# A change to a kernel

A Trainium2 kernel in Tile for eight cores. Each change is traced through the code before it is run; then its result is given, and at the end why.

## The inputs

From the reference program:

~~~python
D_MODEL = 1024
BATCH = 1
SEQ = 2048
DEPTH = 1
CHUNK = 64
Q_BLOCK = 128
MLA_WIDTH = D_MODEL // 2
MLA_V_DIM = 64
MLA_HEADS = MLA_WIDTH // MLA_V_DIM
MLA_QK_NOPE = 64
MLA_QK_ROPE = 32
MLA_Q_RANK = D_MODEL // 4
MLA_KV_RANK = D_MODEL // 8
ROPE_THETA = 10000.0
GDN_WIDTH = D_MODEL // 4
GDN_HEAD_DIM = 64
GDN_HEADS = GDN_WIDTH // GDN_HEAD_DIM
GDN_CONV = 4
POOL_WIDTH = D_MODEL - MLA_WIDTH - GDN_WIDTH
POOL_WINDOWS = (2, 4, 8, 16)
POOL_GROUPS = 4
POOL_GROUP_DIM = POOL_WIDTH // POOL_GROUPS
MIX_WIDTH = MLA_WIDTH + GDN_WIDTH + POOL_WIDTH
IN_SIZES = (MLA_Q_RANK, MLA_KV_RANK, MLA_QK_ROPE, GDN_WIDTH, GDN_WIDTH, GDN_WIDTH, GDN_WIDTH, GDN_HEADS, GDN_HEADS, POOL_WIDTH)
IN_PROJ_DIM = sum(IN_SIZES)
N_GROUPS = 4
EXPERTS_PER_GROUP = 8
N_EXPERTS = N_GROUPS * EXPERTS_PER_GROUP
TOP_K = 2
EXPERT_FF = D_MODEL // 4
MOE_BLOCK = 128
DEEPNORM_ALPHA = (2 * DEPTH) ** 0.25
DEEPNORM_BETA = (8 * DEPTH) ** -0.25
LN_EPS = 1e-5
RMS_EPS = 1e-6
F32 = jnp.float32
~~~

The reference program's inputs, by name, type and shape, before any split over the cores:

~~~text
x: bfloat16 [1, 2048, 1024]
c: bfloat16 [1, 1024]
w_in: bfloat16 [1, 1024, 1704]
mla_q_norm: bfloat16 [1, 256]
mla_kv_norm: bfloat16 [1, 128]
mla_w_uq: bfloat16 [1, 256, 768]
mla_w_ukv: bfloat16 [1, 128, 1024]
gdn_conv: bfloat16 [1, 4, 768]
gdn_a_log: bfloat16 [1, 4]
gdn_dt_bias: bfloat16 [1, 4]
gdn_out_norm: bfloat16 [1, 64]
pool_w: bfloat16 [1, 4, 64, 64]
pool_scale: bfloat16 [1, 256]
w_out: bfloat16 [1, 1024, 1024]
w_mod: bfloat16 [1, 1024, 6144]
b_mod: bfloat16 [1, 6144]
ln1_g: bfloat16 [1, 1024]
ln1_b: bfloat16 [1, 1024]
ln2_g: bfloat16 [1, 1024]
ln2_b: bfloat16 [1, 1024]
router_w_group: bfloat16 [1, 1024, 4]
router_b_group: bfloat16 [1, 4]
router_w_expert: bfloat16 [1, 1024, 32]
router_b_expert: bfloat16 [1, 32]
moe_w_gate: bfloat16 [1, 32, 1024, 256]
moe_w_up: bfloat16 [1, 32, 1024, 256]
moe_w_down: bfloat16 [1, 32, 256, 1024]
~~~

## The kernel

This version passes the check below. Parts that the changes do not touch are left out, as marked.

~~~python
import contextlib
import ml_dtypes
import numpy as np
from concourse import mybir
import concourse.bass as bass
from concourse.kernels.custom_comms import mesh
F32 = mybir.dt.float32
BF = mybir.dt.bfloat16
FR = mybir.dt.float32r
I32 = mybir.dt.int32
U32 = mybir.dt.uint32
ALU = mybir.AluOpType
AF = mybir.ActivationFunctionType
AX = mybir.AxisListType
# ... lines 15 to 21 left out
def consts():
# ... lines 23 to 41 left out
    c128 = np.zeros((128, 10, 128), np.float32)
# ... lines 43 to 48 left out
    c128[:, 5] = -1.0 * (same16 & (p[None, :] < p[:, None]))
    c128[:, 6] = -1.0 * (same & ~same16 & (p[None, :] < p[:, None]))
    c128[:, 7] = p[:, None] < p[None, :]
    c128[:, 8] = 1.0
    c128[:, 9] = p[None, :]
    cbf = np.zeros((128, 12, 128), np.float32)
    cbf[:, 0:10] = c128
# ... lines 56 to 59 left out
def kernel(tc, ins, outs):
    nc = tc.nc
    V, S, P, SY, T = nc.vector, nc.scalar, nc.gpsimd, nc.sync, nc.tensor
    pid = nc.partition_id()
    rope_np, icnt_np, flag_np, cbf_np = consts()
# ... lines 65 to 76 stand in the diff
        if DUMP is None:
            return
        d = nc.dram_tensor("dbg_" + name, list(ap.shape), ap.dtype)
        DUMP[name] = "dbg_" + name
        SY.dma_start(out=d[tuple(slice(None) for _ in ap.shape)], in_=ap)
    class Scope:
        holes = [[0, ARENA]]
        count = 0
        def __enter__(self):
            Scope.count += 1
            self.tags, self.mine, self.uid = {}, [], Scope.count
            return self
        def __exit__(self, *exc):
            for o, n in self.mine:
                Scope.holes.append([o, o + n])
            merged = []
            for lo, hi in sorted(Scope.holes):
                if merged and merged[-1][1] == lo:
                    merged[-1][1] = hi
                else:
                    merged.append([lo, hi])
            Scope.holes[:] = merged
        def reserve(self, key, shape, dt, bufs=1):
            if key not in self.tags:
                n = int(np.prod(shape[1:])) * {F32: 4, FR: 4, I32: 4, U32: 4, BF: 2}[dt]
                n = (n + 31) // 32 * 32 * bufs
                fit = [x for x in Scope.holes if x[1] - x[0] >= n]
                if not fit:
                    raise MemoryError("%s: %d bytes, holes %r" % (key, n, Scope.holes))
                hole = min(fit, key=lambda x: x[1] - x[0])
                self.tags[key] = hole[0]
                self.mine.append((hole[0], n))
                hole[0] += n
        def tile(self, shape, dt, tag=None, bufs=1, name=None):
            key = tag or name
            self.reserve(key, shape, dt, bufs)
            return arena.tile(list(shape), dt, tag="%s_%d" % (key, self.uid), bufs=bufs, name=name or tag, offset=self.tags[key])
    Scope.holes = [[0, ARENA]]
    with tc.sbuf_pool(name="arena", bufs=1, reuse_waits="tile") as arena, Scope() as pers:
        cur = [None, None]
        def ps(tag, shape=(128, 512), dt=F32):
            return cur[0].tile(list(shape), dt, tag=tag, bufs=cur[1][tag], name=tag)
        @contextlib.contextmanager
        def psum(name, b):
            with tc.psum_pool(name=name, bufs=1, reuse_waits="tile") as p_:
                cur[:] = [p_, b]
                yield
        identb = pers.tile([128, 128], BF, name="identb")
        identr = pers.tile([128, 128], FR, name="identr")
        c128 = pers.tile([128, 10, 128], F32, name="c128")
        xo = pers.tile([128, 2, 1024], BF, name="xo")
        concat = pers.tile([128, 8, 256], BF, name="concat")
        every2 = pers.tile([128, 8, 4], F32, name="every2")
        part_d = nc.dram_tensor("part", [2048, 1024], BF)
# ... lines 131 to 137 stand in the diff
            S.activation(out, in_, AF.Ln, scale=scale, bias=eps[0:out.shape[0], :])
            S.activation(out, out, AF.Exp, scale=-0.5)
        mp, fb = Scope().__enter__(), Scope().__enter__()
# ... lines 141 to 179 left out
        def exchange(items):
            with tc.collective(replica_groups=G8, shared_outs=[it[0] for it in items], sems=len(items)) as cc:
                incs = []
                for i, (o_, i_, kind, pat, sizes) in enumerate(items):
                    incs.append(cc.remote_dma_broadcast_einops(o_, i_, remote_sem=cc.sems[i], sizes=sizes, **{kind: pat}))
                for i, it in enumerate(items):
                    cc.wait_inc(cc.sems[i], incs[i], acquire=[it[0]])
        with psum("psx", {"a": 4, "s": 3, "pv": 1}), tc.manual_schedule():
# ... lines 188 to 404 left out
            for a in (0, 2):
                V.tensor_tensor(QK[:, a:a + 2, :], pqs[a][:], rms[:, 0:1, :].to_broadcast([128, 2, 256]), ALU.mult)
            S.copy(qkvT[:, 2, :], pp2[:])
            S.copy(qkvT[:, 3, :], pp3[:])
            pab = [projab(0)]
            Vs = mx.tile([128, 8, 2, 64], BF, name="Vs")
            for t in range(2):
                pt = ps("a", (128, 512))
                T.matmul(pt[:], cr[:, 2, t * 128:(t + 1) * 128], wv[:], start=True, stop=True)
                S.activation(Vs[:, :, t, :], pt[:].rearrange("p (h f) -> p h f", h=8), AF.Copy, scale=rmsv[:, t:t + 1])
            AP_ = "R (S b) a f -> S (a b) R f"
            exchange([(kT[0:96], QK[:, 6:12, :], "rearrange", AP_, {"b": 16}),
                      (qT[0:96], QK[:, 0:6, :], "rearrange", AP_, {"b": 16}),
                      (Vr[:].rearrange("p r t f -> p r (t f)"), Vs[:].rearrange("p r t f -> p r (t f)"), "rearrange", "R P S F -> S P R F", None)])
            V.tensor_copy(identr[:], cbf[:, 0, :])
# ... lines 420 to 432 stand in the diff
            with nc.allow_non_contiguous_dma(reason="small column loads"):
                SY.dma_start(out=bm2[:], in_=b_mod[0][bass.ds(pid * 512 + 2048, 512)].rearrange("(t p) -> p t", p=128))
            SY.dma_start(out=tick[:], in_=Vr[0:1, 0, 0, 0:16])
            SY.dma_start(out=wm2[:], in_=w_mod[0][:, bass.ds(pid * 512 + 2048, 512)].rearrange("(k p) f -> p k f", p=128))
            for h in range(8):
                SY.dma_start(out=woutT[h * 16:(h + 1) * 16, 0:4, :], in_=w_out[h * 64:(h + 1) * 64, :].rearrange("(a b) n -> b a n", b=16))
            SY.dma_start(out=woutT[:, 4:8, :], in_=w_out[512:1024, :].rearrange("(a p) n -> p a n", p=128))
            for g in range(4):
                e = pid + g * 8
                SY.dma_start(out=wgu[:, g, :, 0:256], in_=ins["moe_w_gate"][0, bass.ds(e, 1)].rearrange("o (k p) f -> p (o k) f", p=128))
                SY.dma_start(out=wgu[:, g, :, 256:512], in_=ins["moe_w_up"][0, bass.ds(e, 1)].rearrange("o (k p) f -> p (o k) f", p=128))
            same = c128[:, 2, :]
# ... lines 445 to 447 left out
            sb = Scope().__enter__()
# ... lines 449 to 472 left out
            def robin(*gens):
                gens = list(gens)
                while gens:
                    for g_ in list(gens):
                        try:
                            v_ = next(g_)
                        except StopIteration:
                            gens.remove(g_)
                            continue
                        yield v_
# ... lines 483 to 509 left out
            def gdn_front():
# ... lines 511 to 557 left out
                pg = ps("a", (128, 4, 8))
# ... lines 559 to 603 left out
            def body(gb_):
# ... lines 605 to 613 left out
                def prep(t):
                    s = st[t]
                    tk = slice(t * 128, t * 128 + 128)
                    pk = ps("a", g4)
                    for h in range(4):
                        T.matmul(pk[:, h], kTm[:, h, tk], qkv[:, 2 + h // 2, tk], start=True, stop=True)
                    yield
                    Pm = mt(t, "Pm")
                    V.tensor_tensor(Pm[:], pk[:], D1[:, t], ALU.mult)
                    yield
                    pT_ = ps("a", g4, BF)
                    for h in range(4):
                        T.transpose(pT_[:, h], Pm[:, h], identb[:])
                    s["N1"], s["N1T"], s["nAo"], s["X1"] = mt(t, "N1"), mt(t, "N1T"), mt(t, "nAo"), mt(t, "X1")
                    V.tensor_tensor(s["N1T"][:], Pm[:], cmask(3), ALU.mult)
                    P.tensor_tensor(s["X1"][:], s["N1T"][:], cmask(0), ALU.add)
                    yield
                    V.tensor_tensor(s["N1"][:], pT_[:], cmask(5), ALU.mult)
                    V.tensor_tensor(s["nAo"][:], pT_[:], cmask(6), ALU.mult)
# ... lines 633 to 655 left out
                def solve(t):
                    s = st[t]
                    N1, N1T, nAo, X = s["N1"], s["N1T"], s["nAo"], s["X1"]
# ... lines 659 to 701 left out
            def tail(gb_):
# ... lines 703 to 722 left out
                def chunkops(n):
                    t, m = n // 2, n % 2
                    if m == 0:
                        (S.copy if t else V.tensor_copy)(Wp[:, t].rearrange("p c (h d) -> p (c h) d", h=2), UWb[:, t, :, 64:128])
                    kd2 = kdm[:, t, m, :]
                    pm_ = ps("a", (128, 2, 2, 128))
                    for c in range(2):
                        T.matmul(pm_[:, c, 1], kd2[:, c * 128:c * 128 + 128], UWb[:, t, 2 * c:2 * c + 2, 0:64], start=True, stop=True)
                    for c in range(2):
                        T.matmul(pm_[:, c, 0], identb[:], glI[:, n, c], start=True, stop=False)
                        T.matmul(pm_[:, c, 0], Wp[:, t, c], kd2[:, c * 128:c * 128 + 128], start=False, stop=True)
                    if m == 0:
                        pn_ = ps("a", (128, 2, 128))
                        for c in range(2):
                            T.matmul(pn_[:, c], identb[:], glI[:, n, c], start=True, stop=False)
                            T.matmul(pn_[:, c], kd2[:, c * 128:c * 128 + 128], Wp[:, t, c], start=False, stop=True)
                    yield
                    for o in range(2):
                        S.activation(Bc[o * 64:o * 64 + 64, n], pm_[o * 64:o * 64 + 64, :, 1, o * 64:o * 64 + 64], AF.Copy, scale=-1.0)
# ... lines 742 to 751 stand in the diff
                    p_ = px[c]
                    T.matmul(p_[:, 0:128], MT[:, 1, c], Mn[:, 0, c], start=True, stop=True)
                    T.matmul(p_[:, 128:256], Mn[:, 1, c], MT[:, 3, c], start=True, stop=True)
# ... lines 755 to 760 left out
                for c in range(2):
                    S.copy(pw_[:, c].rearrange("p a f -> p (a f)"), px[c][:, 0:384])
# ... lines 763 to 771 left out
                S.copy(tot[:, :, 0:256], px[:])
                V.tensor_tensor(tot[:, :, 256:320], pb_[:], b2_[:, :, 1].bitcast(F32), ALU.add)
                exchange([(tots[:].rearrange("p r c f -> p r (c f)"), tot[:].rearrange("p c f -> p (c f)"), "repeat", "R p f -> S p R f", None)])
                yield from robin(opieces(0), opieces(1))
# ... lines 776 to 779 left out
                for c in range(2):
                    V.tensor_scalar(concat[:, 6 + c, :], pt[:, c, :], pscale[:, c:c + 1], None, ALU.mult)
                pre = gb_.tile([128, 8, 2, 64], BF, name="pre")
# ... lines 783 to 791 stand in the diff
                    return tots[:, r, c, 128:256]
                def Br(r):
                    return tots[:, r, :, 256:320]
                p1 = ps("a", (128, 3, 2, 64))
                p2 = ps("a", (128, 2, 2, 128))
                for i, r in enumerate((1, 3, 5)):
                    for c in range(2):
                        T.matmul(p1[:, i, c], MTr(r, c), Br(r - 1)[:, c], start=True, stop=True)
                for i, r in enumerate((3, 5)):
# ... lines 801 to 805 left out
                G2 = gb_.tile([128, 2, 2, 128], BF, name="G2")
# ... lines 807 to 846 left out
                def gout(t):
# ... lines 848 to 852 left out
                    o_ = gb_.tile([128, 4, 64], F32, tag="o_", bufs=2, name="o_")
                    V.tensor_tensor(o_[:].rearrange("p h d -> p (h d)"), po_[:], O0[:, t], ALU.add)
                    os = gb_.tile([128, 4, 64], F32, tag="os", bufs=2, name="os")
                    S.activation(os[:], o_[:], AF.Square)
                    yield
                    oss = gb_.tile([128, 4], F32, tag="oss", bufs=2, name="oss")
                    V.tensor_reduce(oss[:], os[:], AX.X, ALU.add)
                    rsq(oss[:], oss[:], 1.0 / 64.0, eps6)
                    yield
                    V.tensor_tensor(o_[:], o_[:], oss[:, :, None].to_broadcast([128, 4, 64]), ALU.mult)
                    yg = gb_.tile([128, 256], BF, tag="yg", bufs=2, name="yg")
                    V.tensor_tensor(yg[:], o_[:].rearrange("p h d -> p (h d)"), zs[:, t], ALU.mult)
                    yield
                    py = ps("a", (128, 2, 128), BF)
                    for c in range(2):
                        T.transpose(py[:, c], yg[:, c * 128:c * 128 + 128], identb[:])
# ... lines 869 to 889 stand in the diff
                SY.dma_start(out=brb[:, 8:40], in_=ins["router_b_expert"][0:1, :].to_broadcast([128, 32]))
# ... lines 891 to 911 stand in the diff
                    sl = slice((q % 2) * 512, (q % 2) * 512 + 512)
                    pf = pt[:].rearrange("p a f -> p (a f)")
                    if q // 2 == 0:
                        S.activation(gt1b[:, sl], pf, AF.Copy, bias=1.0)
                    elif q // 2 == 1:
                        S.copy(B2[:, sl], pf)
                    elif q // 2 == 2:
                        V.scalar_tensor_tensor(G2[:, sl], pf, 1.0, lnr1[:, 1, sl], ALU.add, ALU.mult)
                        P.tensor_tensor(B2[:, sl], B2[:, sl], G2[:, sl], ALU.add)
                        V.scalar_tensor_tensor(G2[:, sl], pf, 1.0, lnr1[:, 0, sl], ALU.add, ALU.mult)
# ... lines 922 to 928 stand in the diff
                fb.__exit__()
                wd.append(wts.tile([128, 4, 2, 1024], BF, name="wdn"))
                for g in range(4):
                    SY.dma_start(out=wd[0][:, g, :, :], in_=ins["moe_w_down"][0, bass.ds(pid + g * 8, 1)].rearrange("o (k p) f -> p (o k) f", p=128))
                SY.dma_start(out=part_d[:, :].rearrange("(p a) (q f) -> p (a q) f", p=128, q=4), in_=zt[:, None, :].to_broadcast([128, 64, 256]))
# ... lines 934 to 937 left out
                    yield
                col = md.tile([128, 4], F32, name="col2")
                V.tensor_reduce(col[:], pt[:], AX.X, ALU.add)
# ... lines 941 to 953 stand in the diff
                        banks[t, n] = b_ = ps("a")
                        T.matmul(b_[:], idal[:, 0], xo[:, t, sl], start=True, stop=False, skip_group_check=True)
                        T.matmul(b_[:], idal[:, 1], xo[:, t, sl], start=False, stop=False, skip_group_check=True)
                        yield
                        for a in range(4, 8):
                            T.matmul(b_[:], concat[:, a, t * 128:t * 128 + 128], woutT[:, a, sl], start=False, stop=False, skip_group_check=True)
# ... lines 960 to 963 left out
            def pass1(G):
                mcol = mcols[G % 2]
                for qt in range(4 * G, 4 * G + 4):
                    ncol = (qt + 1) * 128
                    nb = (ncol + 511) // 512
# ... lines 969 to 988 left out
            def pass2(G):
                po = ps("pv")
# ... lines 991 to 1014 left out
            def attention():
# ... lines 1016 to 1019 left out
                yield from robin(second, pass1(2))
                yield from robin(pass2(2), pass1(1))
                yield from robin(pass2(1), pass1(0))
                yield from pass2(0)
# ... lines 1024 to 1029 left out
                    next(ag, None)
            for _ in ag:
                pass
            exchange([(concat[:, 0:4, :], attnT[:], "rearrange", "R (a b) S f -> S (R b) a f", {"b": 16})])
# ... lines 1034 to 1050 stand in the diff
            onesb = mo.tile([128, 128], BF, name="onesb")
            m1p = Scope().__enter__()
            h2 = m1p.tile([128, 2, 1024], F32, name="h2")
            hb = m1p.tile([128, 2, 1024], BF, name="hb")
            h2T = m1p.tile([128, 8, 256], FR, name="h2T")
            def small(name, *shape, dt=F32):
                return m1p.tile([128] + list(shape), dt, name=name)
            for i, nme in enumerate(("ln2_g", "ln2_b")):
                SY.dma_start(out=lnr2[:, i, :], in_=ins[nme][0:1, :].to_broadcast([128, 1024]))
            V.tensor_copy(vals[:, :, 0:2], thrtid[:, 16:48].rearrange("p (j v) -> p j v", v=2))
# ... lines 1061 to 1066 stand in the diff
            def stats(t, src, mv_, st):
                bs = st.tile([128, 2, 6], F32, tag="bs", bufs=2, name="bs")
                for n in range(2):
# ... lines 1070 to 1072 left out
            with tc.collective(replica_groups=G8, shared_outs=[hall_d[:, :], Wc[:]], sems=3) as cc:
                def send_hall(t):
                    return cc.remote_dma_broadcast_einops(hall_d[t * 1024:(t + 1) * 1024, :], hb[:, t, :], remote_sem=cc.sems[t], repeat="R p f -> S (R p) f")
                def h2half(t):
                    for n in range(2):
                        sl = slice(n * 512, n * 512 + 512)
                        V.scalar_tensor_tensor(h2[:, t, sl], banks[t, n][:], mv[t][:, 0:1], G2[:, sl], ALU.subtract, ALU.mult)
# ... lines 1080 to 1086 stand in the diff
                        for j in range(4):
                            k = kk * 4 + j
                            T.transpose(pt[:, j], h2[:, t, k * 128:k * 128 + 128], ident)
                        S.copy(h2T[:, kk * 4:kk * 4 + 4, t * 128:t * 128 + 128], pt[:])
                for t in range(2):
                    for n in range(2):
                        sl = slice(n * 512, n * 512 + 512)
                        for a in range(4):
                            T.matmul(banks[t, n][:], concat[:, a, t * 128:t * 128 + 128], woutT[:, a, sl], start=False, stop=a == 3, skip_group_check=True)
                pl = ps("pv", (128, 2, 40))
                lg = small("lg", 2, 40)
                gm, em = small("gm", 2, 8), small("em", 2, 8)
                gi, ei = small("gi", 2, 8, dt=U32), small("ei", 2, 8, dt=U32)
                incs = []
                for t in range(2):
                    stats(t, lambda n: banks[t, n][:], mv[t], m1p)
                    h2half(t)
                    if t == 0:
                        incs.append(send_hall(0))
# ... lines 1106 to 1111 stand in the diff
                    V.max_index(gi[:, t], gm[:, t], lg[:, t, 0:8])
                gif, og, gd = small("gif", 2), small("og", 2, 4), small("gd", 2, 4)
                gs, el, e8 = small("gs", 2), small("el", 2, 4, 8), small("e8", 2, 8)
                iota = c128[:, 9, :]
                V.tensor_copy(gif[:], gi[:, :, 0])
                V.tensor_tensor(gd[:], lg[:, :, 0:4], gm[:, :, 0:1].to_broadcast([128, 2, 4]), ALU.subtract)
                S.activation(gd[:], gd[:], AF.Exp)
                V.tensor_tensor(og[:], iota[:, None, 0:4].to_broadcast([128, 2, 4]), gif[:, :, None].to_broadcast([128, 2, 4]), ALU.is_equal)
                V.tensor_tensor(el[:], lg[:, :, 8:40].rearrange("p t (g e) -> p t g e", g=4), og[:, :, :, None].to_broadcast([128, 2, 4, 8]), ALU.mult)
                V.tensor_reduce(e8[:], el[:].rearrange("p t g e -> p t e g"), AX.X, ALU.add)
# ... lines 1122 to 1124 left out
                er, eif, wv = small("er", 2), small("eif", 2, 2), small("wv", 2, 2)
# ... lines 1126 to 1134 left out
                V.tensor_tensor(we[:], we[:], wv[:, :, :, None].to_broadcast([128, 2, 2, 8]), ALU.mult)
                V.tensor_tensor(e8[:], we[:, :, 0], we[:, :, 1], ALU.add)
                for t in range(2):
                    V.tensor_tensor(Wt[:, :, t, :], e8[:, t, :, None].to_broadcast([128, 8, 4]), og[:, t, None, :].to_broadcast([128, 8, 4]), ALU.mult)
                winc = cc.remote_dma_broadcast_einops(Wc[:].rearrange("p r t g -> p r (t g)"), Wt[:].rearrange("p r t g -> p r (t g)"), remote_sem=cc.sems[2], rearrange="R p S f -> S p R f")
                incs.append(send_hall(1))
# ... lines 1141 to 1143 left out
            for i in range(2):
                S.mul(ag1[:, i, :], lnr1[:, i, :], ALPHA)
            for t in range(2):
# ... lines 1147 to 1153 stand in the diff
            V.memset(msk[:, 16, :], 0.0)
            V.tensor_scalar(msk[:, 0:16], W16, 0.0, None, ALU.is_gt)
            pr = ps("pv", (128, 17, 4))
            T.matmul(pr[:], sutb[:], msk[:], start=True, stop=False, skip_group_check=True)
            for j in range(16):
                T.matmul(pr[:, j + 1:17, :], onesb[:], msk[:, j:j + 1, :].to_broadcast([128, 16 - j, 4]), start=False, stop=j == 15, skip_group_check=True)
            wf = small("wf", 16)
# ... lines 1161 to 1189 stand in the diff
            def indices(nb, st, p_, gidx, sidx, tokw):
                q = st.tile([128, 3, nb], F32, name="q_%d" % nb)
                V.tensor_copy(q[:, 0], p_[:, 0:nb])
                V.scalar_tensor_tensor(q[:, 1], p_[:, nb:2 * nb], 128.0, q[:, 0], ALU.mult, ALU.add)
                V.tensor_scalar(gidx[:], q[:, 1], -1.0, 0.0, ALU.add, ALU.max)
                V.tensor_scalar(q[:, 2], q[:, 0], 0.0, 8192.0, ALU.is_equal, ALU.mult)
# ... lines 1196 to 1295 stand in the diff
            exchange([(comb[t][:], part_d[t * 1024:(t + 1) * 1024, :], "rearrange", "R (S p) f -> S p R f", {"p": 128}) for t in range(2)])
            mv2 = [m3p.tile([128, 2], F32, name="mv2_%d" % t) for t in range(2)]
            py = {}
# ... lines 1299 to 1303 left out
            for t in range(2):
                t2 = m3p.tile([128, 1024], F32, tag="t2", bufs=2, name="t2")
                for n in range(2):
                    sl = slice(n * 512, n * 512 + 512)
                    V.tensor_tensor(t2[:, sl], py[t, n][:], gt2b[:, sl], ALU.mult)
                    V.tensor_tensor(t2[:, sl], t2[:, sl], x1a[:, t, sl], ALU.add)
                stats(t, lambda n: t2[:, n * 512:n * 512 + 512], mv2[t], m3p)
                for n in range(2):
                    sl = slice(n * 512, n * 512 + 512)
                    V.scalar_tensor_tensor(t2[:, sl], t2[:, sl], mv2[t][:, 0:1], lnr2[:, 0, sl], ALU.subtract, ALU.mult)
                for n in range(2):
                    sl = slice(n * 512, n * 512 + 512)
# ... lines 1316 to 1323 left out
~~~

## The check

Each version is built for the chip and then run in the instruction-level simulator with its race detector on. The run must end, and the outputs must be finite and agree with the reference within bounds. A version can fail by a data race, a semaphore race, a deadlock, NaN or inf, wrong values, a read of memory that it has not written, or a refusal by the build. The simulator fills memory that was never written with NaN and refuses most reads of bytes that still belong to an earlier tile. Tile gives a tile its slot at its first write; tiles of one tag take their slots in the order in which the code first writes them, while other ready work may be reordered; a deadlock over slots is found when the kernel is built.

## Change 1, to the kernel above

~~~diff
--- before.py
+++ after.py
@@ -65,12 +65,13 @@
     rope_d = nc.inline_tensor(rope_np, name="rope_tab")
     icnt_d = nc.inline_tensor(icnt_np, name="icnt_tab")
     flag_d = nc.inline_tensor(flag_np, name="flag_tab")
-    tok_np = np.zeros((128, 56), np.float32)
-    tok_np[:, 0:16] = 256.0 + 128.0 * np.arange(16)
+    tok_np = np.zeros((128, 76), np.float32)
+    tok_np[:, 0:15] = 128.0 + 128.0 * np.arange(15)
     tok_np[:, 16:48:2] = np.arange(128)[:, None] + 1.0
     tok_np[:, 17:48:2] = (np.arange(16) // 2 + 8 * (np.arange(16) % 2))[None, :]
-    tok_np[:, 48:52] = 256.0 * np.arange(4) + 1.0
-    tok_np[:, 52:56] = 768.0 - 256.0 * np.arange(4)
+    tok_np[:, 48:52] = np.arange(4) + 1.0
+    tok_np[:, 52:56] = 3.0 - np.arange(4)
+    tok_np[:, 56:76] = (np.arange(4)[None, :] < np.arange(5)[:, None]).reshape(20)
     tok_d = nc.inline_tensor(tok_np, name="thr_tab")
     cbf_d = nc.inline_tensor(cbf_np, name="cbf_tab")
     def dbg(name, ap):
@@ -131,7 +132,7 @@
         hall_d = nc.dram_tensor("hall", [2048, 1024], BF)
         ident = c128[:, 0, :]
         chl = pers.tile([128, 8, 2], BF, name="chl")
-        thrtid = pers.tile([128, 56], F32, name="thrtid")
+        thrtid = pers.tile([128, 76], F32, name="thrtid")
         eps6 = pers.tile([128, 1], F32, name="eps6")
         eps5 = pers.tile([128, 1], F32, name="eps5")
         def rsq(out, in_, scale, eps):
@@ -420,13 +421,13 @@
             V.tensor_copy(triu[:], cbf[:, 1, :])
             V.tensor_copy(pscale[:], pscaleb[:])
             mx.__exit__()
-            wts = Scope().__enter__()
+            wts, wo = Scope().__enter__(), Scope().__enter__()
             md = Scope().__enter__()
             ws = Scope().__enter__()
             wm2 = ws.tile([128, 8, 512], BF, name="wm2")
             bm2 = md.tile([128, 4], BF, name="bm2")
             tick = md.tile([1, 16], BF, name="tick")
-            woutT = wts.tile([128, 8, 1024], BF, name="woutT")
+            woutT = wo.tile([128, 8, 1024], BF, name="woutT")
             wgu = wts.tile([128, 4, 8, 512], BF, name="wgu")
             w_out = ins["w_out"][0]
             wd = []
@@ -742,10 +743,10 @@
                     V.tensor_tensor(MT[:, n], pm_[:, :, 0], smask, ALU.mult)
                     if m == 0:
                         V.tensor_tensor(Mn[:, t], pn_[:], smask, ALU.mult)
-                yield from chunkops(0)
-                yield from chunkops(1)
-                yield from chunkops(2)
-                yield from chunkops(3)
+                def chunks():
+                    for n in range(4):
+                        yield from chunkops(n)
+                yield from robin(chunks(), mprep())
                 Bf = Bc[:].bitcast(F32)
                 px = [ps("a", (128, 512)) for c in range(2)]
                 for c in range(2):
@@ -783,9 +784,9 @@
                 V.memset(pre[:, 0], 0.0)
                 Sb = gb_.tile([128, 4, 2, 128], BF, name="Sb")
                 V.memset(Sb[:], 0.0)
-                alloc_mo()
-                yield from prep()
-                yield 4
+                for a in (0, 1, 2, 3):
+                    P.tensor_tensor(woutT[:, a, :], woutT[:, a, :], gt1b[:], ALU.mult)
+                yield WAIT_UNITS
                 def MTr(r, c):
                     return tots[:, r, c, 0:128]
                 def Mr(r, c):
@@ -869,21 +870,19 @@
                     yield
                     S.copy(concat[:, 4:6, t * 128:t * 128 + 128], py[:])
                 yield from robin(gout(0), gout(1))
+            WAIT_UNITS = 12
             RATE = 1.3
             FRONT_RATE = 2.0
-            mo, ev2 = Scope().__enter__(), []
+            mo, mg, ev2 = Scope().__enter__(), Scope().__enter__(), []
             gt1b = G2 = B2 = gt2b = lnr1 = wr = brb = idal = None
             banks = {}
             def alloc_mo():
-                nonlocal gt1b, lnr1, wr, brb, idal
-                lnr1 = mo.tile([128, 2, 1024], BF, name="lnr1")
-                gt1b = mo.tile([128, 1024], F32, name="gt1b")
+                nonlocal gt1b, wr, brb, idal
+                gt1b = mg.tile([128, 1024], F32, name="gt1b")
                 ev2.append(mo.tile([128, 32], FR, name="ev2"))
                 wr = mo.tile([128, 8, 40], FR, name="wr")
                 brb = mo.tile([128, 40], BF, name="brb")
                 idal = mo.tile([128, 2, 128], BF, name="idal")
-                for i, nme in enumerate(("ln1_g", "ln1_b")):
-                    SY.dma_start(out=lnr1[:, i, :], in_=ins[nme][0:1, :].to_broadcast([128, 1024]))
                 V.memset(brb[:], -3.0e38)
                 V.memset(wr[:].bitcast(F32), 0.0)
                 SY.dma_start(out=brb[:, 0:4], in_=ins["router_b_group"][0:1, :].to_broadcast([128, 4]))
@@ -891,21 +890,16 @@
                 hi = float(np.float32(ml_dtypes.bfloat16(ALPHA)))
                 for i, v_ in enumerate((hi, float(np.float32(ml_dtypes.bfloat16(ALPHA - hi))))):
                     V.tensor_scalar(idal[:, i, :], ident, v_, None, ALU.mult)
-            def prep():
+            def mprep():
                 V.tensor_copy(ev2[0][:], every2[:].rearrange("p r t -> p (r t)"))
                 P.dma_start(out=wr[:, :, 0:4], in_=ins["router_w_group"][0].rearrange("(k p) f -> p k f", p=128))
                 P.dma_start(out=wr[:, :, 8:40], in_=ins["router_w_expert"][0].rearrange("(k p) f -> p k f", p=128))
                 yield from spread_mod((0, 1))
-                for a in (4, 5, 6, 7, 0, 1):
+                for a in (4, 5, 6, 7):
                     P.tensor_tensor(woutT[:, a, :], woutT[:, a, :], gt1b[:], ALU.mult)
-                for a in (2, 3):
-                    for n in range(2):
-                        sl = slice(n * 512, n * 512 + 512)
-                        V.tensor_tensor(woutT[:, a, sl], woutT[:, a, sl], gt1b[:, sl], ALU.mult)
-                        yield
             def spread_mod(qs):
                 for q in qs:
-                    pt = ps("a", (128, 4, 128))
+                    pt = ps("a" if q < 2 else "s", (128, 4, 128))
                     for j in range(4):
                         T.matmul(pt[:, j], ev2[0][:, q * 4 + j:q * 4 + j + 1].to_broadcast([128, 128]), identr[:], start=True, stop=True)
                     yield
@@ -922,7 +916,7 @@
                     else:
                         S.activation(gt2b[:, sl], pf, AF.Copy, bias=1.0)
             def gdn():
-                nonlocal G2, B2, gt2b
+                nonlocal G2, B2, gt2b, lnr1
                 yield from robin(gdn_front(), poolproj())
                 P.tensor_tensor(zs[:].rearrange("p t (h d) -> p (t h) d", h=4), z_sb[:].rearrange("p t (h d) -> p (t h) d", h=4), gogb[:, None, :].to_broadcast([128, 8, 64]), ALU.mult)
                 V.tensor_copy(Vaug[:, :, 0:64], Vr[:].rearrange("p r t f -> p (r t) f"))
@@ -941,13 +935,17 @@
                 V.tensor_tensor(col[:], col[:], bm2[:], ALU.add)
                 exchange([(every2[:], col[:], "repeat", "R p f -> S p R f", None)])
                 ws.__exit__()
+                alloc_mo()
                 with Scope() as gb_:
                     yield from body(gb_)
                 sb.__exit__()
                 with Scope() as gb_:
                     yield from tail(gb_)
-                G2, B2, gt2b = (mo.tile([128, 1024], F32, name=n) for n in ("G2", "B2", "gt2b"))
-                yield from spread_mod(range(2, 8))
+                lnr1 = mo.tile([128, 2, 1024], BF, name="lnr1")
+                gt2b = mo.tile([128, 1024], F32, name="gt2b")
+                G2, B2 = (mg.tile([128, 1024], F32, name=n) for n in ("G2", "B2"))
+                for i, nme in enumerate(("ln1_g", "ln1_b")):
+                    SY.dma_start(out=lnr1[:, i, :], in_=ins[nme][0:1, :].to_broadcast([128, 1024]))
                 for t in range(2):
                     for n in range(2):
                         sl = slice(n * 512, n * 512 + 512)
@@ -1034,17 +1032,17 @@
             md.__exit__()
             mp.__exit__()
             wdn = wd[0]
-            x1a = mo.tile([128, 2, 1024], F32, name="x1a")
             lnr2 = mo.tile([128, 2, 1024], BF, name="lnr2")
             tokw = mo.tile([128, 8], F32, name="tokw")
             gidx = mo.tile([128, 8], I32, name="gidx")
             sidx = mo.tile([128, 8], I32, name="sidx")
-            nrm = mo.tile([128, 2, 1024], F32, name="nrm")
+            x1a = mo.tile([128, 2, 1024], F32, name="x1a")
             ag1 = mo.tile([128, 2, 1024], F32, name="ag1")
             Wc = mo.tile([128, 8, 2, 4], F32, name="Wc")
             OH = mo.tile([128, 16, 128], BF, name="OH")
             vals = mo.tile([128, 16, 4], BF, name="vals")
-            sf = mo.tile([128, 2, 16], F32, name="sf")
+            blk = mo.tile([128, 16], F32, name="blk")
+            oei = mo.tile([1, 16], I32, name="oei")
             nov = mo.tile([128, 8], F32, name="nov")
             iotab = mo.tile([128, 128], BF, name="iotab")
             sutb = mo.tile([128, 128], BF, name="sutb")
@@ -1061,6 +1059,8 @@
             V.tensor_copy(iotab[:], c128[:, 9, :])
             V.tensor_copy(sutb[:], c128[:, 7, :])
             V.memset(onesb[:], 1.0)
+            for _ in spread_mod(range(2, 6)):
+                pass
             mv = [small("mv%d" % t, 2) for t in range(2)]
             nmr = [small("nmr%d" % t, 1) for t in range(2)]
             Wt = small("Wt", 8, 2, 4)
@@ -1080,7 +1080,8 @@
                     for n in range(2):
                         sl = slice(n * 512, n * 512 + 512)
                         V.scalar_tensor_tensor(h2[:, t, sl], h2[:, t, sl], mv[t][:, 1:2], B2[:, sl], ALU.mult, ALU.add)
-                        S.copy(hb[:, t, sl], h2[:, t, sl])
+                        if t == 0:
+                            S.copy(hb[:, t, sl], h2[:, t, sl])
                 def transposes(t):
                     for kk in range(2):
                         pt = ps("s", (128, 4, 128))
@@ -1106,6 +1107,9 @@
                     transposes(t)
                     for k in range(8):
                         T.matmul(pl[:, t], h2T[:, k, t * 128:t * 128 + 128], wr[:, k, :], start=k == 0, stop=k == 7)
+                S.copy(hb[:, 1, :], h2[:, 1, :])
+                for _ in spread_mod(range(6, 8)):
+                    pass
                 for t in range(2):
                     V.tensor_tensor(lg[:, t], pl[:, t], brb[:], ALU.add)
                     V.max(gm[:, t], lg[:, t, 0:8])
@@ -1147,7 +1151,7 @@
                 V.scalar_tensor_tensor(nmr[t][:], mv[t][:, 0:1], -1.0, mv[t][:, 1:2], ALU.mult, ALU.mult)
                 for n in range(2):
                     sl = slice(n * 512, n * 512 + 512)
-                    S.activation(nrm[:, t, sl], banks[t, n][:], AF.Identity, scale=mv[t][:, 1:2], bias=nmr[t][:])
+                    S.activation(x1a[:, t, sl], banks[t, n][:], AF.Identity, scale=mv[t][:, 1:2], bias=nmr[t][:])
             S.preload_act_table_set("silu_and_others")
             W16 = Wc[:].rearrange("p r t g -> p (r t) g")
             msk = small("msk", 17, 4, dt=BF)
@@ -1161,29 +1165,41 @@
             V.tensor_reduce(wf[:], W16, AX.X, ALU.add)
             V.tensor_copy(vals[:, :, 2], wf[:])
             V.tensor_tensor(vals[:, :, 3], wf[:], vals[:, :, 2], ALU.subtract)
-            blk, adj = small("blk", 4, 14), small("adj", 4)
-            V.tensor_tensor(blk[:], pr[:, 16, :, None].to_broadcast([128, 4, 14]), thrtid[:, None, 0:14].to_broadcast([128, 4, 14]), ALU.is_gt)
-            V.memset(nov[:, 0:1], 0.0)
-            V.tensor_reduce(adj[:], blk[:], AX.X, ALU.add)
-            for g in range(4):
-                V.tensor_tensor(nov[:, g + 1:g + 2], nov[:, g:g + 1], adj[:, g:g + 1], ALU.add)
-            V.scalar_tensor_tensor(adj[:], nov[:, 0:4], 128.0, thrtid[:, 52:56], ALU.mult, ALU.add)
-            sl1, ov = small("sl1", 16, 4), small("ov", 16, 4)
-            V.scalar_tensor_tensor(ov[:], pr[:, 0:16], 256.0, adj[:, None, :].to_broadcast([128, 16, 4]), ALU.is_ge, ALU.mult)
-            V.tensor_tensor(sl1[:], pr[:, 0:16], thrtid[:, None, 48:52].to_broadcast([128, 16, 4]), ALU.add)
-            V.tensor_tensor(sl1[:], sl1[:], ov[:], ALU.add)
-            V.tensor_tensor(sl1[:], sl1[:], msk[:, 0:16], ALU.mult)
-            s16 = small("s16", 16)
-            V.tensor_reduce(s16[:], sl1[:], AX.X, ALU.add)
-            si = small("si", 3, 16, dt=I32)
-            V.tensor_scalar(si[:, 0, :], s16[:], -1.0, None, ALU.add)
-            V.tensor_scalar(si[:, 1, :], si[:, 0, :], 7, None, ALU.arith_shift_right)
-            V.tensor_scalar(si[:, 2, :], si[:, 0, :], 127, None, ALU.bitwise_and)
-            V.tensor_copy(sf[:], si[:, 1:3, :])
+            mg_, agp = small("mg_", 16, 4), small("agp", 16)
+            V.tensor_tensor(mg_[:], msk[:, 0:16], thrtid[:, None, 48:52].to_broadcast([128, 16, 4]), ALU.mult)
+            V.tensor_reduce(agp[:], mg_[:], AX.X, ALU.add)
+            sl1, r16, low = small("sl1", 16, 4), small("r16", 16), small("low", 16)
+            V.tensor_tensor(sl1[:], pr[:, 0:16], msk[:, 0:16], ALU.mult)
+            blk15, adj = small("blk15", 4, 15), small("adj", 4)
+            V.tensor_tensor(blk15[:], pr[:, 16, :, None].to_broadcast([128, 4, 15]), thrtid[:, None, 0:15].to_broadcast([128, 4, 15]), ALU.is_gt)
+            V.tensor_reduce(r16[:], sl1[:], AX.X, ALU.add)
+            V.tensor_reduce(adj[:], blk15[:], AX.X, ALU.add)
+            P.tensor_scalar(low[:], r16[:], 128.0, None, ALU.mod)
+            def onehot(lo, hi):
+                for j in range(lo, hi):
+                    V.tensor_scalar(OH[:, j, :], iotab[:], low[:, j:j + 1], None, ALU.is_equal)
+            tri, ovs, bv, hl = small("tri", 5, 4), small("ovs", 16, 4), small("bv", 16), small("hl", 16)
+            V.tensor_tensor(tri[:], adj[:, None, :].to_broadcast([128, 5, 4]), thrtid[:, 56:76].rearrange("p (k g) -> p k g", g=4), ALU.mult)
+            onehot(0, 2)
+            V.tensor_reduce(nov[:, 0:5], tri[:], AX.X, ALU.add)
+            V.scalar_tensor_tensor(hl[:], low[:], -1.0, r16[:], ALU.mult, ALU.add)
+            onehot(2, 4)
+            V.tensor_tensor(adj[:], nov[:, 0:4], thrtid[:, 52:56], ALU.add)
+            onehot(4, 6)
+            V.tensor_tensor(ovs[:], msk[:, 0:16], adj[:, None, :].to_broadcast([128, 16, 4]), ALU.mult)
+            onehot(6, 8)
+            V.tensor_reduce(bv[:], ovs[:], AX.X, ALU.add)
+            onehot(8, 10)
+            V.scalar_tensor_tensor(bv[:], hl[:], 1.0 / 128.0, bv[:], ALU.mult, ALU.add)
+            onehot(10, 12)
+            V.scalar_tensor_tensor(bv[:], hl[:], 128.0, bv[:], ALU.is_ge, ALU.mult)
+            onehot(12, 14)
+            V.tensor_tensor(blk[:], bv[:], agp[:], ALU.add)
+            onehot(14, 16)
             def lookup(lo, nb, st, p_):
                 oj0 = st.tile([128, 16, nb], BF, name="oj0_%d" % lo)
                 OJ = st.tile([128, 16, 4, nb], BF, name="OJ_%d" % lo)
-                V.tensor_tensor(oj0[:], c128[:, 9:10, lo:lo + nb].to_broadcast([128, 16, nb]), sf[:, 0, :, None].to_broadcast([128, 16, nb]), ALU.is_equal)
+                V.tensor_tensor(oj0[:], c128[:, 9:10, lo + 1:lo + nb + 1].to_broadcast([128, 16, nb]), blk[:, :, None].to_broadcast([128, 16, nb]), ALU.is_equal)
                 V.tensor_tensor(OJ[:], oj0[:, :, None, :].to_broadcast([128, 16, 4, nb]), vals[:, :, :, None].to_broadcast([128, 16, 4, nb]), ALU.mult)
                 for j in range(16):
                     T.matmul(p_[:], OH[:, j, :], OJ[:, j].rearrange("p v b -> p (v b)"), start=j == 0, stop=j == 15)
@@ -1196,100 +1212,118 @@
                 V.scalar_tensor_tensor(sidx[:], q[:, 2], -1.0, q[:, 1], ALU.add, ALU.add)
                 V.tensor_copy(q[:, 2], p_[:, 2 * nb:3 * nb])
                 V.tensor_tensor(tokw[:], q[:, 2], p_[:, 3 * nb:4 * nb], ALU.add)
-            for j in range(16):
-                V.tensor_scalar(OH[:, j, :], iotab[:], sf[:, 1, j:j + 1], None, ALU.is_equal)
             pi = ps("pv", (128, 32))
             lookup(0, 8, m1p, pi)
             indices(8, m1p, pi, gidx, sidx, tokw)
+            oer, oef = small("oer", 16, 3), small("oef", 16)
+            V.tensor_tensor(oer[0:1], c128[0:1, 9, 0:16, None].to_broadcast([1, 16, 3]), nov[0:1, None, 1:4].to_broadcast([1, 16, 3]), ALU.is_ge)
+            V.tensor_reduce(oef[0:1], oer[0:1], AX.X, ALU.add)
+            V.tensor_copy(oei[:], oef[0:1])
             dbg("Wc", Wc[:].rearrange("p r t g -> p (r t g)"))
             dbg("h2", h2[:].rearrange("p t d -> p (t d)"))
             dbg("gidx", gidx[:])
             dbg("tokw", tokw[:])
             m1p.__exit__()
+            mg.__exit__()
+            wo.__exit__()
         if STOP == "disp":
             return
-        with Scope() as m2p, psum("pse", {"a": 2, "g": 2, "u": 2, "s": 2}):
+        with Scope() as m2p, psum("pse", {"a": 2, "gu": 2, "s": 3}):
             def gather(idx):
                 xg = m2p.tile([128, 1024], BF, tag="xg", bufs=8, name="xg")
                 P.indirect_dma_start(out=xg[:], out_offset=None, in_=hall_d[:, :], in_offset=bass.IndirectOffsetOnAxis(ap=idx, axis=0))
                 return xg
             def scatter(idx, yb):
-                P.indirect_dma_start(out=part_d[:, :], out_offset=bass.IndirectOffsetOnAxis(ap=idx, axis=0), in_=yb[:], in_offset=None, bounds_check=2047, oob_is_err=False)
+                return P.indirect_dma_start(out=part_d[:, :], out_offset=bass.IndirectOffsetOnAxis(ap=idx, axis=0), in_=yb[:], in_offset=None, bounds_check=2047, oob_is_err=False)
             def turn(xg, xT, b, E=None):
                 pt = ps("a", (128, 8, 128), BF)
                 for k in range(8):
                     T.transpose(pt[:, k], xg[:, k * 128:k * 128 + 128], identb[:])
                 (E or V.tensor_copy)(xT[:, :, b * 128:b * 128 + 128], pt[:])
-            def gateup(xT, w, nt, act):
-                pg, pu = ps("g", (128, 2, nt)), ps("u", (128, 2, nt))
+            def gateup(xT, w, act):
+                pg = ps("gu", (128, 4, 128))
                 for m in range(4):
                     for k in range(8):
-                        T.matmul((pg if m < 2 else pu)[:, m % 2], w(k, m), xT[:, k], start=k == 0, stop=k == 7)
-                sg = m2p.tile([128, 2, nt], F32, tag="sg%d" % nt, bufs=2, name="sg")
-                S.activation(sg[:], pg[:], AF.Silu)
-                V.tensor_tensor(act[:], sg[:], pu[:], ALU.mult)
-            def down(act, b, wd_, tw, sidx_):
+                        T.matmul(pg[:, m], w(k, m), xT[:, k], start=k == 0, stop=k == 7)
+                sg = m2p.tile([128, 2, 128], F32, tag="sg", bufs=2, name="sg")
+                S.activation(sg[:], pg[:, 0:2], AF.Silu)
+                V.tensor_tensor(act[:], sg[:], pg[:, 2:4], ALU.mult)
+            def down(act, wd_, tw, sidx_):
                 yb = m2p.tile([128, 1024], BF, tag="yb", bufs=4, name="yb")
                 for n in range(2):
                     po = ps("s")
                     for k in range(2):
-                        T.matmul(po[:], act[:, k, b * 128:b * 128 + 128], wd_(k, n), start=k == 0, stop=k == 1)
+                        T.matmul(po[:], act[:, k], wd_(k, n), start=k == 0, stop=k == 1)
                     if n == 0:
                         S.activation(yb[:, 0:512], po[:], AF.Copy, scale=tw)
                     else:
                         V.tensor_scalar(yb[:, 512:1024], po[:], tw, None, ALU.mult)
-                scatter(sidx_, yb)
+                return scatter(sidx_, yb)
+            xgs, stg, scs = [], [], []
             with tc.manual_schedule():
-                xgs = [gather(gidx[:, j:j + 1]) for j in range(8)]
+                for j in range(4):
+                    xgs.append(gather(gidx[:, j:j + 1]))
+                tick3 = m2p.tile([1, 16], BF, name="tick3")
+                SY.dma_start(out=tick3[:], in_=xgs[3][0:1, 0:16])
+                for i in range(4):
+                    ej = nc.values_load(oei[0:1, i:i + 1], engines=[mybir.EngineType.SP], min_val=0, max_val=3)
+                    sgu, sdn = m2p.tile([128, 8, 512], BF, name="sgu%d" % i), m2p.tile([128, 2, 1024], BF, name="sdn%d" % i)
+                    SY.dma_start(out=sgu[:], in_=wgu[:, bass.ds(ej, 1)].rearrange("p o k f -> p (o k) f"))
+                    SY.dma_start(out=sdn[:], in_=wdn[:, bass.ds(ej, 1)].rearrange("p o k f -> p (o k) f"))
+                    stg.append((sgu, sdn))
+                for j in range(4, 8):
+                    xgs.append(gather(gidx[:, j:j + 1]))
                 for t in range(2):
-                    P.tensor_tensor(x1a[:, t, :], nrm[:, t, :], ag1[:, 0, :], ALU.mult)
+                    P.tensor_tensor(x1a[:, t, :], x1a[:, t, :], ag1[:, 0, :], ALU.mult)
                     P.tensor_tensor(x1a[:, t, :], x1a[:, t, :], ag1[:, 1, :], ALU.add)
                 acts, xTs = {}, {}
-                def TT(e):
-                    xTs[e] = m2p.tile([128, 8, 256], BF, tag="xT", bufs=2, name="xT")
-                    for b in range(2):
-                        turn(xgs[2 * e + b], xTs[e], b)
-                def GU(e):
-                    acts[e] = m2p.tile([128, 2, 256], BF, tag="act", bufs=2, name="act")
-                    gateup(xTs[e], lambda k, m: wgu[:, e, k, m * 128:m * 128 + 128], 256, acts[e])
-                def DN(e):
-                    for b in range(2):
-                        j = 2 * e + b
-                        down(acts[e], b, lambda k, n: wdn[:, e, k, n * 512:n * 512 + 512], tokw[:, j:j + 1], sidx[:, j:j + 1])
-                for f, e in ((TT, 0), (TT, 1), (GU, 0), (TT, 2), (GU, 1), (DN, 0), (TT, 3), (GU, 2), (DN, 1), (GU, 3), (DN, 2), (DN, 3)):
-                    f(e)
-                S.preload_act_table_set("natural_log_exp_and_others")
+                def TT(j):
+                    xTs[j] = m2p.tile([128, 8, 128], BF, tag="xT", bufs=3, name="xT")
+                    turn(xgs[j], xTs[j], 0)
+                def GU(j):
+                    acts[j] = m2p.tile([128, 2, 128], BF, tag="act", bufs=2, name="act")
+                    w = wgu[:, j] if j < 4 else stg[j - 4][0][:]
+                    gateup(xTs[j], lambda k, m: w[:, k, m * 128:m * 128 + 128], acts[j])
+                def DN(j):
+                    w = wdn[:, j] if j < 4 else stg[j - 4][1][:]
+                    sc_ = down(acts[j], lambda k, n: w[:, k, n * 512:n * 512 + 512], tokw[:, j:j + 1], sidx[:, j:j + 1])
+                    for s_ in scs:
+                        tc.declare_no_dep(sc_.ins, s_.ins, reason="rows of different tokens")
+                    scs.append(sc_)
+                TT(0)
+                TT(1)
+                GU(0)
+                for j in range(1, 8):
+                    if j + 1 < 8:
+                        TT(j + 1)
+                    GU(j)
+                    DN(j - 1)
+                DN(7)
             novi = mo.tile([1, 1], I32, name="novi")
             V.tensor_copy(novi[:], nov[0:1, 4:5])
-            nover = nc.values_load(novi[0:1, 0:1], min_val=0, max_val=14)
-            with tc.If(nover > 0):
-                ogidx, osidx = (m2p.tile([128, 14], I32, name=n) for n in ("ogidx", "osidx"))
-                otokw = m2p.tile([128, 14], F32, name="otokw")
-                pi = ps("s", (128, 56))
-                lookup(8, 14, m2p, pi)
-                indices(14, m2p, pi, ogidx, osidx, otokw)
-                oer = m2p.tile([1, 14, 3], F32, name="oer")
-                oef = m2p.tile([1, 14], F32, name="oef")
-                oei = m2p.tile([1, 14], I32, name="oei")
-                V.tensor_tensor(oer[:], c128[0:1, 9, 0:14, None].to_broadcast([1, 14, 3]), nov[0:1, None, 1:4].to_broadcast([1, 14, 3]), ALU.is_ge)
-                V.tensor_reduce(oef[:], oer[:], AX.X, ALU.add)
-                V.tensor_copy(oei[:], oef[:])
+            nover = nc.values_load(novi[0:1, 0:1], min_val=0, max_val=15)
+            with tc.If(nover > 4):
+                ogidx, osidx = (m2p.tile([128, 11], I32, name=n) for n in ("ogidx", "osidx"))
+                otokw = m2p.tile([128, 11], F32, name="otokw")
+                pi = ps("s", (128, 44))
+                lookup(8, 11, m2p, pi)
+                indices(11, m2p, pi, ogidx, osidx, otokw)
                 def over(j):
-                    ej = nc.values_load(oei[0:1, j:j + 1], engines=[mybir.EngineType.PE], min_val=0, max_val=3)
+                    ej = nc.values_load(oei[0:1, j + 4:j + 5], engines=[mybir.EngineType.PE], min_val=0, max_val=3)
                     xT = m2p.tile([128, 8, 128], BF, tag="oxT", bufs=1, name="oxT")
                     turn(gather(ogidx[:, j:j + 1]), xT, 0)
                     act = m2p.tile([128, 2, 128], BF, tag="oact", bufs=1, name="oact")
-                    gateup(xT, lambda k, m: wgu[:, bass.ds(ej, 1), k, m * 128:m * 128 + 128].rearrange("p o f -> p (o f)"), 128, act)
-                    down(act, 0, lambda k, n: wdn[:, bass.ds(ej, 1), k, n * 512:n * 512 + 512].rearrange("p o f -> p (o f)"), otokw[:, j:j + 1], osidx[:, j:j + 1])
+                    gateup(xT, lambda k, m: wgu[:, bass.ds(ej, 1), k, m * 128:m * 128 + 128].rearrange("p o f -> p (o f)"), act)
+                    down(act, lambda k, n: wdn[:, bass.ds(ej, 1), k, n * 512:n * 512 + 512].rearrange("p o f -> p (o f)"), otokw[:, j:j + 1], osidx[:, j:j + 1])
                 def nest(j):
-                    for i in range(2):
-                        over(j + i)
-                    if j + 2 < 14:
-                        with tc.If(nover > j + 2):
-                            nest(j + 2)
+                    over(j)
+                    if j + 1 < 11:
+                        with tc.If(nover > j + 5):
+                            nest(j + 1)
                 nest(0)
         wts.__exit__()
         with Scope() as m3p, psum("psc", {"a": 4}), tc.manual_schedule():
+            S.preload_act_table_set("natural_log_exp_and_others")
             comb = [m3p.tile([128, 8, 1024], BF, name="comb%d" % t) for t in range(2)]
             ob = m3p.tile([128, 2, 1024], BF, name="ob")
             fin = m3p.tile([128, 8, 2, 1024], BF, name="fin")
~~~

### Trace

1. Hunks in order.
- `tok_np` grows to 76 columns: 15 thresholds 128..1920, 48:52 = g+1, 52:56 = 3-g, 56:76 a 5x4 strict prefix mask. `thrtid` follows.
- `woutT` moves to scope `wo`.
- Body: `chunks()` runs in `robin` with `mprep()`, on tag "a".
- Tail: `alloc_mo()`/`prep()` are replaced by four Pool multiplies of `woutT` 0..3 and `yield WAIT_UNITS`.
- `gt1b`, `G2`, `B2` move to scope `mg`; `lnr1`, `gt2b` are allocated after tail. `spread_mod(2..7)` moves after attention, on tag "s".
- `x1a` replaces `nrm`; new `blk`, `oei`.
- `hb` copy for t=1 is moved after the transposes.
- Slot arithmetic is rewritten: 128-row blocks, `ALU.mod` on Pool, `onehot`.
- Experts: 8 blocks, 4 of them the first block of an expert, 4 overflow blocks with weights staged by SP DMA; `declare_no_dep` between scatters; `psum` tags a 2, gu 2, s 3.
- Overflow `If(nover > 4)`, 11 blocks, nested singly.

2. Constants. `tok_np[:, 56:76]` at k, g is 1 where g < k, so `nov[k]` is the sum of adj for g<k, k=0..4. For count n, `blk15` counts thresholds 128, 256, ..., 1920 with n > threshold: n=128 gives 0, n=129 gives 1, n=2048 gives 15. That is the overflow block count ceil(n/128)-1. `thrtid[:, None, 0:15]` fits. Other readers: 16:48 feeds `vals`, unchanged. The DMA that fills `thrtid` lies in an unseen part; nothing printed shows whether it names 56 columns. If it uses `thrtid[:]` and `tok_d` whole, both are 76.

3. Rank. `pr[:, j]` is the exclusive count: `sutb` gives p < i inside the column, `onesb` adds earlier columns to j+1..16. `msk[:,16]` is zero, so `pr[:,16]` is the total. `r16` = rank in the token's own group, since the `Wt` line writes only `og`'s group: at most one group per token. `low = r16 mod 128`, `hl = r16 - low`, `hl/128` = block number b. `agp` = g+1, or 0 without a mask.

4. Block number. First block (hl=0): `bv*is_ge` yields 0, so `blk` = g+1. Overflow b>=1: bv = nov[g]+3-g+b, plus g+1 gives nov[g]+b+4. With lookup comparing to `lo+1..`, block index = blk-1: g for firsts; nov[g]+b+3 for overflows, so overflow b=1 of the first group is index 4. This is contiguous. Masked rows give blk 0, matching no column starting at 1. With lo=0, columns 1..8; with lo=8, columns 9..19 cover indices 8..18.

5. Maximum count. Total over the core's groups of tokens: each token is in one group, and only weights for this core's expert in it, so at most 2048 rows over 4 experts. Sum of ceil(n/128)-1 <= 15. Index max 4+14=18. Loop of 11 blocks covers 8..18. `If(nover > 4)` enters with overflow 5, over(0) uses index 8 and `oei[4]`; `nover > j+5` guards j+1. With j=9: nover > 14 enters over(10), index 18, `oei[14]`. Consistent.

6. `oei`: for overflow i, the sum over g=1..3 of i >= nov[g]. That is the group of overflow block i. If i exceeds nover, it gives 3: in range 0..3. `oer[0:1]` uses iota columns 0..15. `values_load` with max 3 is legal. `blk` columns for unused blocks: lookup yields zeros, gidx = max(-1,0)=0, sidx = 8192-1+0 = out of bounds, skipped by `bounds_check`. Fine.

7. Write dtype into `oei` on partition 0: `V.tensor_copy(oei[:], oef[0:1])` writes I32 from F32 in SBUF. Legal.

8. Operands. `V.tensor_tensor(sl1[:], pr[:, 0:16], msk, mult)` has one PSUM input. `blk15` has one PSUM input, `thrtid` SBUF. `P.tensor_scalar(low, r16, 128.0, None, mod)` is SBUF only; Pool may do elementwise work. Whether the mod op is accepted on Pool the Trainium skill does not say. It stands as a build question. `scalar_tensor_tensor(bv, hl, 1/128, bv)` in place, same address element by element, is order safe. `hl[:]` times 128.0 `is_ge` then `mult`: as intended.

9. `onehot` scalars `low[:, j:j+1]` are F32 pointer scalars as `sf` was; `iotab` BF holds 0..127 exactly. Masked rows: r16=0, low=0, OH hits column 0, but OJ is 0 because blk is 0. Good. Is the read of `low` by DVE after Pool ordered? Tile writes all semaphores.

10. `msk` is BF and `thrtid` F32 into F32 `mg_`; fine. `vals` 2 and 3: a hi/lo split of the weight, unchanged. One detail: `q[:,1] = p[nb:2nb]*128 + p[0:nb]`: tile number r-permuted, 1-based token, as before.

11. `mprep` timing. `every2` comes from the exchange before `alloc_mo()`, so `ev2`'s copy reads written data. `gt1b` is allocated by `alloc_mo()` before `body`. `spread_mod((0,1))` writes gt1b halves, reading `identr`, written earlier. q//2==0 writes gt1b only; no lnr1 needed. Then woutT 4..7 are scaled, and 0..3 in the tail, before the bank matmuls `woutT[:, a]` a in 4..7 (after tail) and 0..3 after attention. All eight are scaled exactly once.

12. Does `mprep` hold PSUM "a" in a harmful order? Tag "a" has 4 slots. Each chunkops holds `pm_` and, with m=0, `pn_`; spread_mod holds `pt`. Robin: chunk0 allocates pm_, pn_, yields. mprep allocates pt q=0, matmuls, yields. chunk0 evacuates pm_, pn_, advances to chunk1's first yield, pm_1. mprep evacuates pt0 and allocates pt1. No slot demand waits on a later release: at most pm_, pn_, pt plus one. First-write order equals code order. No cycle shows.

13. `P.dma_start(out=wr...)` into FR from bfloat16 is as before; wr zeroed by `V.memset` in `alloc_mo`.

14. `spread_mod(range(2, 6))` now. q=2,3: `S.copy(B2)`. q=4,5: G2 = (pf+1)*lnr1[1]; B2 += G2; G2 = (pf+1)*lnr1[0]. The order of q ensures B2 is written first: sl halves match. Then q=6,7: `gt2b`. `ps("s")` requires `cur` to be the psx pool with s=3: still inside `with psum("psx")` since `m1p.__exit__()` and `if STOP` sit at the with's end. `ev2[0]` lives in `mo`, kept. `identr` persistent. Before `h2half`: yes, the loop precedes the cc block.

15. `banks` use `ps("a")`, four banks, held from after the tail until the `x1a` activation. Is "a" used with all four banks held? The banks were on "a" already, while spread used "a" before them. With q>=2 on "s", no demand on "a" remains. `transposes` uses "s" too: 3 slots. `pl` "pv" single; its writes come after attention's `po`. Then `pr` on "pv" after pl's read by `lg`; `pi` on "pv" after pr's readers. pr is read by `sl1` and `blk15`, both before `lookup`. Good.

16. Manual schedule order: q=6,7 spread after transposes; matmul, then S evacuations. ScalarE has `S.copy(hb[:,1])` after the transposes and `send_hall(1)` follows later. hb[:,1] is written whole from h2[:,1] which DVE finished. Good. `gt2b` is read in m3p; `mo` retains it. Is `gt2b` nonlocal in gdn: `nonlocal G2, B2, gt2b, lnr1` yes.

17. Scope holes. `mo` and `mg` are entered before; `wo` is within wts's time. `mg.__exit__()` and `wo.__exit__()` free `gt1b`, G2, B2, woutT. Later users: G2/B2 only in h2half; woutT only in bank matmuls; gt1b only for woutT. lnr1 is in `mo`: `ag1` uses it. `ag1` is read in pse. Fine. `lnr2` and `gt2b` in mo survive.

18. `__exit__` merging: holes are merged by adjacency; scopes exit out of order safely. Space: stg adds 4*(8192+4096)=48 KiB, xg 16 KiB, xT 3*2 KiB=6, yb 8, act 1, sg 2; freed: woutT 16, gt1b+G2+B2 12, plus m1p's scratch and nrm's 8. Whether a best-fit hole exists cannot be totalled from the page, as ARENA is left out.

19. Expert phase PSUM: a 2 banks ([128,8,128] BF = 2 KiB), gu 2, s 3: 7 of 8 banks. `pg` (128,4,128) F32 is one 2 KiB bank; four accumulation groups m=0..3 run one after the other, each start at k=0. By the Trainium skill's PSUM page a `first_mm` clears the whole bank's bits, not data; group m-1 is complete by then, so nothing is lost. `pi` (128,44) fits.

20. `S.activation(sg, pg[:,0:2])` and DVE reading pg[:,2:4]: DVE depends on sg, thus ordered; PE done before both.

21. Staging DMA: `wgu[:, bass.ds(ej,1)]` has 128 partitions, inner runs. `sgu[:]` matches (8,512). SP `values_load` from oei: SP waits for DVE's copy. `tick3` waits for gather 3, so SP orders after it; the four gathers do not depend on SP. No cycle. wdn/wgu loads are awaited by Tile. `rearrange("p o k f -> p (o k) f")` merges o=1,k.

22. Gathers 0..7 hold 8 xg slots, bufs=8; over's ninth gather waits for xg[0]'s transposes. Fine. xT bufs 3: TT(j+1) at j, live j, j+1. acts bufs 2: GU(j), DN(j-1) reads act j-1; GU(j+1) reuses act j-1's slot after DN(j-1). Good.

23. yb bufs 4, the fifth write waits on scatter 0's completion, Tile-tracked. `declare_no_dep` between scatters: rows are distinct, as a token belongs to one expert per core, so DRAM writes are to disjoint rows; out-of-bounds rows are dropped. The remaining question is whether the race detector takes the dynamic whole-tensor pattern as a conflict despite the declaration. The declaration is an API with a reason argument; the page shows no rule on the detector. Order to readers: the exchange reading part_d has to come after each scatter, and each scatter after the zero-fill. Over's scatters are ordered against all eight tracked ones.

24. Does removing edges between scatters drop the last one's coverage? The exchange must wait for all eight. If Tile keeps only the last writer, earlier ones would have no wait of their own. Tile tracks accessors by history; with edges declared absent, how history treats overwritten writers is not shown on the page. This is the riskiest point.

25. `x1a` in place on Pool: `x1a*ag1[0]`, `+ag1[1]`; Pool instructions act on the same partitions per core, and Tile synchronises. x1a was written by S within psx. Good. `nov[:, 0:5]` in F32; `novi` reads 4:5.

26. Overflow in `If`: `gateup` uses "gu" and `turn` "a". PE only registers, for matmul w slices; `w(k,m)` works with dynamic. `over` is nested 11 deep; registers per over are PE loads. Previously 14 loads nested by 7. Eleven `If`s deep on one `nover` value is a build burden but each compares one register; not shown to fail.

27. The `preload_act_table_set` moves to after the If, in manual schedule; harmless.

28. Weighing: slot arithmetic, weight scaling and PSUM order all close on printed lines. Open: `declare_no_dep` with the detector, mod on Pool, and space. Riskiest new access is the unordered scatters into `part_d`, closed by each token having one `og` group. The forecast is a pass, with a data race on the scatters as the likeliest alternative.

Verdict before the run: it passes the check (chance of passing: 69 in 100).

### Result

The version was refused by the build.

~~~text
AssertionError: tensor_scalar on nc.gpsimd: op0=mod and op1=bypass must each be one of bypass, add, subtract, mult, max, min, is_equal, is_gt, is_ge, is_le, is_lt, the Pool engine's TENSOR_SCALAR op set (neuron-cc: NCC_IXCG966 "Instruction engine check failed (Pool)"; a bit-vector op pair is a Vector-engine-only form there, NCC_IBIR766). not_equal and the bit-vector ops run on nc.vector.tensor_scalar; divide, pow, mod and abs_max on neither engine's tensor_scalar
~~~

## Trying a fix

Step 8 left `mod` on Pool open; the message names op0=mod and op1=bypass and bars mod on either engine. The 128.0 in `P.tensor_scalar(low[:], r16[:], 128.0, None, ALU.mod)` is a power of two, so the old integer form supplies the remainder: I32 copy, Vector `bitwise_and` with 127, F32 copy.

~~~diff
--- before.py
+++ after.py
@@ -1175,5 +1175,8 @@
             V.tensor_reduce(r16[:], sl1[:], AX.X, ALU.add)
             V.tensor_reduce(adj[:], blk15[:], AX.X, ALU.add)
-            P.tensor_scalar(low[:], r16[:], 128.0, None, ALU.mod)
+            ri = small("ri", 2, 16, dt=I32)
+            V.tensor_copy(ri[:, 0, :], r16[:])
+            V.tensor_scalar(ri[:, 1, :], ri[:, 0, :], 127, None, ALU.bitwise_and)
+            V.tensor_copy(low[:], ri[:, 1, :])
             def onehot(lo, hi):
                 for j in range(lo, hi):
~~~

Ranks are whole numbers from 0 to 2047, so the F32 to I32 copy, the mask and the copy back are exact, and masked rows stay 0. The mask repeats the passing kernel's Vector form. `ri` adds 128 bytes per partition to `m1p`. The refusal may have hidden a later fault: arena space for the staged weights, or the detector's view of the scatters under `declare_no_dep`. Those weigh more than the patch. Chance of passing: 77 in 100.

The patched version passed the check.

The run confirms that the build accepts the remainder and that the change's slot arithmetic, staged weights and scatters pass the check; it was not run on a chip. The patch cures the fault for the check and adds no order beyond the data's own. It gives up computing `low` on Pool, since Vector now takes three instructions for it. No other printed line uses `ALU.mod`.

## Why change 1 failed

The deciding rule is the build's own assertion: `tensor_scalar` on `nc.gpsimd` accepts a fixed op set, tested on the call as written before any value is simulated. SBUF operands do not widen that set. Before the change, the slot within a block came from `si` through `ALU.bitwise_and` on `V`, a bit-vector op that the message places on Vector. For non-negative whole numbers that mask equals the remainder.

On a chip. The build refuses this version, so no program exists and nothing reaches a chip.

The trace in hindsight. Step 8 quoted the deciding line but stopped short. It checked that the operands are in SBUF, assumed "Pool may do elementwise work", and left the operation as "a build question". Step 28 then forecast a pass with that item open. The printed diff held a warning: the removed lines got the slot within a block with `ALU.bitwise_and` on `V`, while the other printed `P.tensor_tensor` arithmetic uses `ALU.mult` and `ALU.add`. The new line changed engine and operation together. That marks the place to doubt; the exact op set comes from the message.

Step 28 ranked the `declare_no_dep` scatters as the likeliest fault. The patched version keeps them and passes, so that suspicion was no fault under this check. It also settles, for this check, the space that step 18 could not total.

Three smaller slips did not bear on the result. Step 1 puts the `robin(chunks(), mprep())` hunk in the body, but `chunkops` and that hunk stand under `def tail(gb_)`. Step 8 reads `hl[:]` "times 128.0", but the line compares `hl` with 128.0 by `ALU.is_ge` and then multiplies the outcome by `bv`. Step 2 gives the overflow block count as ceil(n/128)-1 without exception; for an empty group that is -1, while `blk15` counts no threshold and gives 0.

To carry over. When a change moves an arithmetic step to `nc.gpsimd` or gives it a new `ALU` operation, check that operation against the engine's op set for that instruction, not only the operands' memory and dtype.
